# A change to a kernel

A Trainium2 kernel in raw Bass. Each change is traced through the code before it is run; then its result is given, and at the end why.

## The inputs

From the reference program:

~~~python
D_MODEL = 1024
BATCH = 1
SEQ = 256
DEPTH = 1
POOL_WINDOWS = (2, 4, 8, 16)
POOL_WIDTH = D_MODEL // 2
POOL_GROUP = POOL_WIDTH // len(POOL_WINDOWS)
HEAD_DIM = 64
N_HEADS = (D_MODEL // 2) // HEAD_DIM
N_KV_HEADS = 2
ATTN_WIDTH = N_HEADS * HEAD_DIM
KV_WIDTH = N_KV_HEADS * HEAD_DIM
WINDOW = 128
BLOCK = 128
ROPE_THETA = 500000.0
ROT_DIM = HEAD_DIM // 4
MIX_WIDTH = POOL_WIDTH + ATTN_WIDTH
IN_WIDTH = POOL_WIDTH + ATTN_WIDTH + 2 * KV_WIDTH
D_FF = 2816
EPS = 1e-6
NEG_INF = -1e30
CHUNK = 64
Q_BLOCK = 128
N_MEM = 256
SSD_HEADS = 16
SSD_HEAD_DIM = 64
SSD_D_INNER = SSD_HEADS * SSD_HEAD_DIM
SSD_GROUPS = 4
SSD_STATE = 128
SSD_CONV = 4
SSD_XBC = SSD_D_INNER + 2 * SSD_GROUPS * SSD_STATE
MLA_HEADS = 16
MLA_Q_RANK = 384
MLA_KV_RANK = 256
MLA_NOPE = 64
MLA_ROPE = 32
MLA_V = 64
ROPE_THETA_2 = 10000.0
MIX_WIDTH_2 = SSD_D_INNER + MLA_HEADS * MLA_V
IN_SSD = SSD_D_INNER + SSD_XBC + SSD_HEADS
IN_MLA = MLA_Q_RANK + MLA_KV_RANK + MLA_ROPE
MEM_HEADS = 4
def setup_inputs(seed=0):
    out = dict(first_inputs(seed))
    for name, value in second_inputs(seed + 1).items():
        if name != "x":
            out[name + "_2"] = value
    return out
def setup_inputs(seed=0):
    import zlib
    import numpy as np
    out = dict(_drawn_inputs(seed))
    spreads = {}
    factors = {'sinks': 5.391,
     'ffn2_post': 3.181,
     'norm_mix_w_2': 4.384,
     'ssd_conv_b_2': 8.0,
     'ssd_norm_w_2': 6.729,
     'mla_q_norm_w_2': 8.0,
     'mla_kv_norm_w_2': 8.0,
     'norm_memx_w_2': 8.0,
     'norm_mem_w_2': 8.0,
     'norm_ffn_w_2': 6.183,
     'ffn_conv_b_2': 26.319,
     'norm_final_w_2': 22.069,
     'ssd_d_2': 24.293}
    for name, (base, spread) in spreads.items():
        noise = np.random.default_rng([zlib.crc32(name.encode()), seed]).standard_normal(out[name].shape)
        drawn = base * np.exp(spread * noise) if base else spread * noise
        out[name] = __import__('jax').numpy.asarray(drawn.astype(out[name].dtype))
    for name, factor in factors.items():
        out[name] = (out[name] * factor).astype(out[name].dtype)
    return out
~~~

## The kernel

This version passes the check below. Parts that the changes do not touch are left out, as marked.

~~~python
from contextlib import ExitStack
import numpy as np
import concourse.bass as bass
from concourse import mybir
F32 = mybir.dt.float32
F32R = mybir.dt.float32r
BF16 = mybir.dt.bfloat16
I32 = mybir.dt.int32
ACT = mybir.ActivationFunctionType
ALU = mybir.AluOpType
AX = mybir.AxisListType
P = 128
TT = 2
S = TT * P
# ... lines 15 to 23 left out
SH, SP_, SG, SN = 16, 64, 4, 128
# ... lines 25 to 61 left out
WINDOWS = [(0, (0, 1, 2, 3)), (0, (4, 5, 6, 7)), (1, (0, 1)), (1, (2, 3)), (1, (4, 5)), (1, (6, 7))]
# ... lines 63 to 70 left out
    ROWS[_name] = (_tile, _at[_tile], _k)
    _at[_tile] += _k
ROW_TILES = [_at[0], _at[1], 128, 48]
COL_AT = [0, ROW_TILES[0], ROW_TILES[0] + ROW_TILES[1], ROW_TILES[0] + ROW_TILES[1] + 128]
NCOLS = COL_AT[3] + 48
COL_F0 = NCOLS
FCONV = COL_AT[2]
GAIN = {"f0": "ffn1_pre", "win": "mix_pre", "wa": "g_attn", "wp": "g_pool", "f1": "ffn2_pre", "in2": "norm_mix_w_2",
        "out_ssd": "ssd_norm_w_2", "mla": "mla_q_norm_w_2", "mk": "norm_mem_w_2", "mq": "norm_memx_w_2",
        "f2": "norm_ffn_w_2"}
def col(name):
    if name == "ffn1_pre":
        return COL_F0
    t, r, _ = ROWS[name]
# ... lines 85 to 91 stand in the diff
    c[:, C_ID:C_ID + P] = np.eye(P)
    c[:, C_TRI:C_TRI + P] = i[:, None] <= i[None, :]
    c[:, C_GT:C_GT + P] = i[:, None] > i[None, :]
    t = np.arange(S)
    for g, w in enumerate(POOL_WINDOWS):
        m = ((t[:, None] <= t[None, :]) & (t[:, None] > t[None, :] - w)) / np.minimum(t + 1, w)[None, :]
        m = m - np.eye(S)
        at = C_BAND + g * 384
        c[:, at:at + S] = m[:P]
        c[:, at + S:at + 384] = m[P:, P:]
    c[:, C_MASK:C_MASK + P] = np.where(i[None, :] > i[:, None], 0.0, NEG)
    c[:, C_MASK + P:C_MASK + 2 * P] = np.where(i[None, :] <= i[:, None], 0.0, NEG)
# ... lines 104 to 109 stand in the diff
        q[t, :, t * P:t * P + 64] = 1.0
        k[t, :, t * P + 64:(t + 1) * P] = NEG
    return c, np.stack([q, k]).reshape(2, 2, MH * S)
def two_blocks(nc, a, consts, mla_rows, out):
    with ExitStack() as ctx:
        def sb(name, shape, dt=F32):
            return ctx.enter_context(nc.sbuf_tensor(name, shape, dt))
        def sem(name):
            return ctx.enter_context(nc.semaphore(name))
        raw = [sb(f"raw{i}", [P, UW]) for i in range(RING)]
        w_hi = [sb(f"w_hi{i}", [P, UW], F32R) for i in range(RING)]
        w_lo = [sb(f"w_lo{i}", [P, UW], F32R) for i in range(RING)]
        X = sb("X", [P, TT, D])
        xs = sb("xs", [P, TT, D])
# ... lines 124 to 130 left out
        cst = sb("cst", [P, C_N])
        cols = sb("cols", [P, NCOLS + KT])
        rows_f0 = sb("rows_f0", [KT, P])
        ident_bf = sb("ident_bf", [P, P], BF16)
        mask_bf = sb("mask_bf", [P, 2 * P], BF16)
# ... lines 136 to 145 left out
        NA = TT * NFREQ
        ang = sb("ang", [P, 2, TT, NFREQ])
        turns = sb("turns", [P, 2, TT, NFREQ])
        trig = sb("trig", [P, 2, TT, NFREQ])
        sink_row = sb("sink_row", [P, HEADS])
        neg_sinks = sb("neg_sinks", [P, HEADS])
        (mx1, neg1, arg1, sexp1, sum1, den1, rec1) = (sb(n, [P, TT * HEADS]) for n in (
            "mx1", "neg1", "arg1", "sexp1", "sum1", "den1", "rec1"))
        head_rows = sb("head_rows", [P, 3, SH])
        mx = sb("mx", [P, TT, 4])
        neg_max = sb("neg_max", [P, 2, TT, 4])
        p_sum = sb("p_sum", [P, 2, TT, 4])
        rec = sb("rec", [P, 2, TT, 4])
        conv_now = sb("conv_now", [P, 8, 2])
        k_rope = sb("k_rope", [P, TT, ROPE])
        sm = sb("sm", [P, 12, TT * SH])
        with ExitStack() as under_arena:
            under_arena.enter_context(nc.sbuf_tensor("below_spare", [P, 10592], F32))
# ... lines 164 to 169 stand in the diff
            if len(dims) == 2:
                return v.rearrange("p (a b) -> p a b", a=dims[0])
            if len(dims) == 3:
                return v.rearrange("p (a b c) -> p a b c", a=dims[0], b=dims[1])
            return v
        rows = view(0, 4, P)
        act_in = view(0, TT, 512)
        conv_y = view(1024, 4, S)
        silu_g = view(2048, 2, 256)
        act_s = view(2560, 2, 256)
        z1 = view(0, TT, 1280)
        qT1 = view(2560, 4, S)
        kT1 = view(3584, S)
        dT = view(3840, 4, S)
        pool_y = view(4864, TT, PW)
        o1 = view(5888, TT, PW)
        prob1 = [view(6912 + i * 512, 512) for i in range(2)]
        probT1 = [view(at, 512) for at in (7936, 9728)]
        w_pool_sb = view(8704, 4, P)
        pool_scale = view(9216, 512)
        zg = view(0, TT, D)
        tail = view(2048, TT, TAILW)
        xbcT = view(3424, 16, S)
        xbc_in = [view(7520 + i * 1024, TT, 512) for i in range(2)]
# ... lines 194 to 203 stand in the diff
        o2 = view(7520, TT, D)
        k_tok = view(9568, TT, MH, QK)
        v_tok = view(12640, TT, MH * MV)
        kT2 = view(14688, MH, S)
        kT3 = view(4096, KT, S)
        v3 = view(6144, TT, D)
        qT3 = view(8192, KT, S)
        o3 = view(10240, TT, D)
        PROB = {"mla": (4448, 9568, 1536), "mem": (12288, 14336, 1024)}
        def prob(gi):
            at, _, n = PROB[GROUPS[gi][0]]
            return view(at + gi % 2 * n, n)
        def prob_T(gi):
            _, at, n = PROB[GROUPS[gi][0]]
            return view(at + gi % 2 * n, n)
        ps = ctx.enter_context(nc.psum_tensor("ps", [P, 8, 512], F32))
        dn = ps[:, 4:8, :].rearrange("p (t h) n -> p t (h n)", t=TT)
        y_banks = ps[:, 6:8, :].rearrange("p b n -> p (b n)")
        sums_of = lambda name: ssq_mla if name == "mla" else ssq
        factors_of = lambda name: rstd_mla if name == "mla" else rstd
        def banks(b, n):
            return ps[:, b:b + n, :].rearrange("p b n -> p (b n)")
# ... lines 226 to 231 stand in the diff
        def bh(ap, n):
            return ap.unsqueeze(1).broadcast_to([ap.shape[0], n] + list(ap.shape[1:]))
        weights_in = [sem(f"weights_in{i}") for i in range(RING)]
        (rounded, resid, unit_used) = map(sem, ("rounded", "resid", "unit_used"))
        x_in = [sem(f"x_in{t}") for t in range(TT)]
        (small_in, pos_in, ident_in, rows_in, gain_in, mem_in, mask_rows_in, out_written) = map(sem, (
            "small_in", "pos_in", "ident_in", "rows_in", "gain_in", "mem_in", "mask_rows_in", "out_written"))
        (cols_ps, cols_ready, consts_bf, half_ready, exp_warm) = map(sem, (
            "cols_ps", "cols_ready", "consts_bf", "half_ready", "exp_warm"))
        (ang_ready, trig_ready) = map(sem, ("ang_ready", "trig_ready"))
        (ssq_done, rstd_done, scaled, xt_ps, xt_hi, xt_lo) = map(sem, (
            "ssq_done", "rstd_done", "scaled", "xt_ps", "xt_hi", "xt_lo"))
        (gu_ps, silu_done, s_ready, hT_ps, hT_hi_done, hT_lo_done) = map(sem, (
            "gu_ps", "silu_done", "s_ready", "hT_ps", "hT_hi_done", "hT_lo_done"))
        (end_hT_ps, end_hT_hi, end_hT_lo, half_done) = map(sem, (
            "end_hT_ps", "end_hT_hi", "end_hT_lo", "half_done"))
        (first_rounded, first_resid) = map(sem, ("first_rounded", "first_resid"))
        (u_ready, uT_ps, taps_ready, tap2, tap1, tap0, conv_silu, conv_s) = map(sem, (
            "u_ready", "uT_ps", "taps_ready", "tap2", "tap1", "tap0", "conv_silu", "conv_s"))
        (post_ssq_done, post_sum_done, post_rstd_done, post_t, x_half, x_ready) = map(sem, (
            "post_ssq_done", "post_sum_done", "post_rstd_done", "post_t", "x_half", "x_ready"))
        (z1_act, z1_dve, pool_half, dT_ps, dT_ready, pool_ps, pool_ready) = map(sem, (
            "z1_act", "z1_dve", "pool_half", "dT_ps", "dT_ready", "pool_ps", "pool_ready"))
        (rope1_done, qT1_ps, kT1_ps, qT1_ready, kT1_ready) = map(sem, (
            "rope1_done", "qT1_ps", "kT1_ps", "qT1_ready", "kT1_ready"))
        (sc1_ps, neg1_ready, p1_ready, arg1_ready, sexp1_ready, pT1_ps, pT1_act, pT1_dve, o1_ps, o1_ready) = map(sem, (
            "sc1_ps", "neg1_ready", "p1_ready", "arg1_ready", "sexp1_ready", "pT1_ps", "pT1_act", "pT1_dve", "o1_ps",
            "o1_ready"))
        (wa_factor0, wa_scaled0) = map(sem, ("wa_factor0", "wa_scaled0"))
        (sc_ps, negm_ready, p_ready, pT_ps, pT_ready, o_ps, o_ready) = map(sem, (
# ... lines 262 to 267 stand in the diff
        (xs_ps, xs_tok_ready, xdt_ready, skip_ready, xd_end_ready, steps_ready, dm_ps, dm_exp, dm_masked, y_ps,
         off_ps, y_ready) = map(sem, ("xs_ps", "xs_tok_ready", "xdt_ready", "skip_ready", "xd_end_ready",
                                      "steps_ready", "dm_ps", "dm_exp", "dm_masked", "y_ps", "off_ps", "y_ready"))
        (q2_act, q2_dve, kv_ps, kv_act, kv_dve, k_rope_done, k_rope_spread, rope2_done, mT_ps, mT_act,
         mT_dve) = map(sem, ("q2_act", "q2_dve", "kv_ps", "kv_act", "kv_dve", "k_rope_done",
                             "k_rope_spread", "rope2_done", "mT_ps", "mT_act", "mT_dve"))
        (m_act, m_dve, m3_ps, m3_act, m3_dve) = map(sem, ("m_act", "m_dve", "m3_ps", "m3_act", "m3_dve"))
        (act_step, dve_step, pool_step) = map(sem, ("act_step", "dve_step", "pool_step"))
        def kt_of(name):
            parts = dict(NORMS)[name]
            return -(-sum(parts) // P) if parts else KT
        def kts(name, k=0):
            i = NIDX[name]
            return sum(kt_of(n) * (TT if n in BY_TILE else 1) for n, _ in NORMS[:i]) + k
# ... lines 282 to 297 left out
        def heads_of(w, v):
            t, heads = WINDOWS[w]
            return v[:, t * HEADS + heads[0]:t * HEADS + heads[-1] + 1]
# ... lines 301 to 330 left out
        block = ctx.enter_context(nc.Block())
# ... lines 332 to 411 left out
        def _(act):
# ... lines 413 to 417 left out
            act.dma_start(cst[:, 0:P], consts[:, 0:P]).then_inc(ident_in, 16)
            act.dma_start(rows_f0[:, :], a["ffn1_pre"][0].rearrange("(r n) -> r n", n=P)).then_inc(ident_in, 16)
            def split(k, c=0):
# ... lines 421 to 426 left out
                act.activation(w_hi[HOME[k]][:, 0:n], raw[k % RING][:, 0:n], ACT.Copy).then_inc(rounded, 1)
            def split_first():
                act.wait_ge(weights_in[0], 32)
                act.activation(w_hi[0][:, 0:UW // 2], raw[0][:, 0:UW // 2], ACT.Copy).then_inc(first_rounded, 1)
                act.activation(w_hi[0][:, UW // 2:UW], raw[0][:, UW // 2:UW], ACT.Copy).then_inc(rounded, 1)
# ... lines 432 to 452 left out
            def turned(name, first, n):
                parts = dict(NORMS)[name]
                for k in range(first, first + n):
                    act.wait_ge(xt_ps, kts(name, min(k // 2 * 2 + 2, kt_of(name))))
                    src = ps[:, TURN_BANK[name] + k // 2, k % 2 * S:k % 2 * S + S]
                    if parts:
                        g = col(GAIN[name]) + k
                        act.activation(xT_hi[:, SLOT0.get(name, 0) + k, :], src, ACT.Copy,
                                       scale=cols[:, g:g + 1]).then_inc(xt_hi, 1)
                    else:
                        act.activation(xT_hi[:, k, :], src, ACT.Copy).then_inc(xt_hi, 1)
# ... lines 464 to 466 left out
            def turned_tile(name, t):
                for k in range(KT):
# ... lines 469 to 471 left out
                    act.activation(xT_hi[:, k, t * P:t * P + P], turn_at(name, t, k), ACT.Copy,
# ... lines 473 to 498 left out
            def chunk(f, conv, k, c, peeled):
# ... lines 500 to 506 left out
                for t in range(TT):
# ... lines 508 to 511 left out
                    if conv:
                        act.activation(act_in[:, t, :], ps[:, t, :], ACT.Copy, scale=rstd[:, t, 0:1]).then_inc(u_ready, 1)
# ... lines 514 to 521 left out
                if conv:
# ... lines 523 to 534 left out
                    act.activation(hT_hi[:, :, :], act_s[:, :, :], ACT.Copy).then_inc(hT_hi_done, 1)
                elif peeled == NCH - 1:
                    for t in range(TT):
                        act.wait_ge(end_hT_ps, TT * f + t + 1)
                        act.activation(hT_half(hT_hi, t), hT_half(ps[:, 2, :].rearrange("p (q n) -> p q n", q=2), t),
                                       ACT.Copy).then_inc(end_hT_hi, 1)
                else:
                    act.wait_ge(hT_ps, j + (hT_n(fc) + 1))
                    act.activation(hT_hi[:, :, :].rearrange("p a b -> p (a b)"), ps[:, 2, :],
                                   ACT.Copy).then_inc(hT_hi_done, 1)
            def feed_forward(f, conv):
                name = f"f{f}"
                u = U0[name]
                if f == 0:
                    act.wait_ge(cols_ps, 1)
                    act.activation(cols[:, COL_F0:COL_F0 + KT], ps[:, 3, 0:KT], ACT.Copy).then_inc(cols_ready, 1)
# ... lines 551 to 565 left out
                if f == 0:
                    act.wait_ge(cols_ps, 2)
                    act.activation(cols[:, 0:NCOLS], ps[:, 3, 0:NCOLS], ACT.Copy).then_inc(cols_ready, 1)
# ... lines 569 to 575 left out
            def exps(gi):
# ... lines 577 to 582 left out
                for t in range(TT):
                    act.wait_ge(negm_ready, 2 * gi + t + 1)
                    n = nk[t] * P
                    for h in range(hg):
                        last = act.activation(prob(gi)[:, at:at + n], banks(0, 3)[:, at:at + n], ACT.Exp,
# ... lines 588 to 604 left out
            def z1_tile0(c, w, bank):
# ... lines 606 to 609 left out
                act.activation(dst, src, ACT.Copy, scale=rstd[:, 0, 0:1]).then_inc(z1_act, 1)
            def window_exps(w):
# ... lines 612 to 614 left out
                t, heads = WINDOWS[w]
                n = (t + 1) * P
                for i, h in enumerate(heads):
                    c = t * HEADS + h
                    last = act.activation(prob1[w % 2][:, i * n:i * n + n], ps[:, w % 2, i * n:i * n + n], ACT.Exp,
                                          bias=neg1[:, c:c + 1], scale=HD ** -0.5, accum_out=sum1[:, c:c + 1])
                last.then_inc(p1_ready, 1)
            def window_pT(w):
# ... lines 623 to 625 left out
                act.activation(probT1[w % 2][:, :], ps[:, 2 + w % 2, :], ACT.Copy).then_inc(pT1_act, 1)
            def sink_exps(t):
                act.wait_ge(arg1_ready, 2 if t == 0 else 6)
                c = t * HEADS
                act.activation(sexp1[:, c:c + HEADS], arg1[:, c:c + HEADS], ACT.Exp).then_inc(sexp1_ready, 1)
# ... lines 631 to 633 left out
            def wa_turned(t):
                act.wait_ge(xt_ps, kts("wa", 4 * t + 4))
                for k in range(4):
                    g = col("g_attn") + k
                    act.activation(xT_hi[:, k, t * P:t * P + P], wa_at(t, k), ACT.Copy,
# ... lines 639 to 648 left out
            act.activation(qT1[:, :, :].rearrange("p a b -> p (a b)"), banks(6, 2), ACT.Copy).then_inc(qT1_ready, 1)
            act.activation(rec1[:, 0:1], neg_half[:, 0:1], ACT.Exp).then_inc(exp_warm, 1)
# ... lines 651 to 669 left out
            act.activation(dT[:, :, :].rearrange("p a b -> p (a b)"), banks(0, 2), ACT.Copy).then_inc(dT_ready, 1)
# ... lines 671 to 685 left out
            for n in range(5):
# ... lines 687 to 690 left out
                if n < 4:
                    if n >= 2:
                        act.wait_ge(xbT_ps, n - 1)
                    act.activation(xbc_in[n % 2][:, 0, :], ps[:, b, :], ACT.Copy,
                                   scale=rstd[:, 0, 0:1]).then_inc(in2_act, 1)
                else:
                    act.activation(tail[:, 0, 0:512], ps[:, b, :], ACT.Copy,
# ... lines 698 to 714 left out
            act.activation(tail[:, 0, 512:TAILW], ps[:, IN2_BANKS[5], 0:TAILW - 512], ACT.Copy,
# ... lines 716 to 719 left out
            act.activation(sm[:, 2, :], sm[:, 1, :], ACT.Exp)
            act.activation(sm[:, 3, 0:SH], head_rows[:, 1, :], ACT.Exp).then_inc(dt_exp, 1)
            act.wait_ge(xs_ps, 1)
            for t in range(TT):
                act.activation(xs_tok[:, t, :], dn[:, t, :], ACT.Copy).then_inc(xs_tok_ready, 1)
            split(u + 14)
            def z_out(n):
                c, b = IN2_CHUNKS[n], IN2_BANKS[n]
                act.wait_ge(unit_used, in2_unit0(n) + 2)
                for t in range(TT):
                    last = act.activation(zg[:, t, 512 * c:512 * c + 512], ps[:, b + t, :], ACT.Copy,
                                          scale=rstd[:, t, 0:1])
                last.then_inc(in2_act, 1)
            def decay_exp(i):
                act.wait_ge(dm_ps, i + 1)
                if i >= 2:
                    act.wait_ge(y_ps, i - 1)
                act.activation(decay[i % 2][:, :, :].rearrange("p a b -> p (a b)"), ps[:, i % 2, :],
                               ACT.Exp).then_inc(dm_exp, 1)
            act.wait_ge(in2_dve, 6)
            squares("mla")
# ... lines 741 to 747 stand in the diff
            split(U0["qup"] + 1)
            for i in range(3, 6):
                decay_exp(i)
            z_out(7)
            decay_exp(6)
            decay_exp(7)
            turned("mla", 0, 5)
            split(U0["qup"] + 2)
            for t in range(TT):
                act.activation(zg[:, t, :], zg[:, t, :], ACT.Silu).then_inc(zs_ready, 1)
            rstd_is("mla")
            for i in range(3):
                if i:
                    split(U0["qup"] + i + 2)
# ... lines 762 to 766 left out
                act.activation(q_tok[:, 0, :, :].rearrange("p a b -> p (a b)")[:, 512 * i:512 * i + 512],
                               ps[:, 2 * i, :], ACT.Copy, scale=rstd_mla[:, 0, 0:1]).then_inc(q2_act, 1)
            for s in range(4):
# ... lines 770 to 776 left out
                act.activation(k_tok[:, 0, 4 * s:4 * s + 4, 0:NOPE], kv[:, :, 0:NOPE], ACT.Copy, scale=rstd_mla[:, 0, 1:2])
                act.activation(v_tok[:, 0, 256 * s:256 * s + 256].rearrange("p (h n) -> p h n", h=4), kv[:, :, NOPE:],
                               ACT.Copy, scale=rstd_mla[:, 0, 1:2]).then_inc(kv_act, 1)
            turned("out_ssd", 0, KT)
            for j in range(0, 16, 2):
                act.wait_ge(mT_ps, j + 1)
                dst = kT2 if j < 8 else qT2
                act.activation(dst[0:QK, 2 * (j % 8):2 * (j % 8) + 2, :], ps[0:QK, (j + 4) % 8, :].rearrange("p (a b) -> p a b", a=2),
                               ACT.Copy).then_inc(mT_act, 1)
# ... lines 786 to 793 left out
            act.activation(kT3[:, 0:4, :].rearrange("p a b -> p (a b)"), banks(0, 2), ACT.Copy).then_inc(m3_act, 1)
# ... lines 795 to 798 left out
            act.activation(v3[:, 0, :], dn[:, 0, :], ACT.Copy).then_inc(m_act, 1)
            dense("mq", 4)
            act.wait_ge(unit_used, END["mq"])
            act.activation(qT3[:, 0:4, :].rearrange("p a b -> p (a b)"), banks(0, 2), ACT.Copy).then_inc(m3_act, 1)
# ... lines 803 to 808 left out
        def _(pool):
# ... lines 810 to 839 left out
            pool.dma_start(cst[:, P:C_N], consts[:, P:C_N]).then_inc(small_in, 16)
# ... lines 841 to 853 left out
            for i, name in enumerate(["ssd_dt_bias_2", "ssd_a_log_2", "ssd_d_2"]):
                pool.dma_start(head_rows[:, i, :], a[name][0].partition_broadcast(P)).then_inc(small_in, 16)
            pool.dma_start(w_pool_sb[:, :, :], a["w_pool"][0].rearrange("g c d -> c g d")).then_inc(small_in, 16)
            pool.dma_start(pool_scale[:, :], a["pool_scale"][0].partition_broadcast(P)).then_inc(small_in, 16)
            load_gain(0)
            post("f0")
            norm("win")
            for t in range(TT):
                pool.wait_ge(ssq_done, parts_done("wa") - 1 + t)
                link(nc.gpsimd.tensor_scalar(rstd[:, t, 0:1], ssq[:, t, 0:1], EPS, None, ALU.add))
                nc.gpsimd.tensor_tensor(rstd[:, t, 0:1], rstd[:, t, 0:1], neg_half[:, 0:1],
                                        ALU.pow).then_inc(rstd_done if t else wa_factor0, 1)
            norm("wp")
            post("wout")
# ... lines 868 to 881 stand in the diff
                nc.gpsimd.tensor_tensor(v, v, bc(head_rows[:, 2, :], SP_), ALU.mult).then_inc(skip_ready, 1)
            for i in range(4):
                step_rows(i)
            pool.wait_ge(xdt_ready, 1)
            pool.wait_ge(cum_exp, 1)
            nc.gpsimd.tensor_tensor(xd_end[:, :].rearrange("p (h n) -> p h n", h=SH),
                                    xdt[:, 0, :].rearrange("p (h n) -> p h n", h=SH),
                                    bc(sm[:, 8, 0:SH], SP_), ALU.mult).then_inc(xd_end_ready, 1)
            skip(0)
            for i in range(4, 8):
                step_rows(i)
            skip(1)
            norm("mla")
            norm("out_ssd")
            pool.wait_ge(k_rope_done, 1)
            for t in range(TT):
                nc.gpsimd.tensor_copy(k_tok[:, t, :, NOPE:QK], bh(k_rope[:, t, :], MH)).then_inc(k_rope_spread, 1)
# ... lines 899 to 902 left out
            both = lambda i: trig[:, i, :, n1:NFREQ].unsqueeze(2).broadcast_to([P, TT, MH, n2])
# ... lines 904 to 909 left out
            TTp(h1, t4[0], t4[1], ALU.subtract)
# ... lines 911 to 929 left out
        def _(dve):
# ... lines 931 to 935 left out
            TTn = nc.vector.tensor_tensor
            STT = nc.vector.scalar_tensor_tensor
            def scale_rows(dst, src, factor):
                return nc.vector.tensor_scalar(dst, src, factor, None, ALU.mult)
            def split(k, c=0):
# ... lines 941 to 944 left out
                TTn(w_lo[HOME[k]][:, 0:n], raw[k % RING][:, 0:n], w_hi[HOME[k]][:, 0:n].bitcast(F32),
                    ALU.subtract).then_inc(resid, 1)
            def split_first():
                dve.wait_ge(first_rounded, 1)
                TTn(w_lo[0][:, 0:UW // 2], raw[0][:, 0:UW // 2], w_hi[0][:, 0:UW // 2].bitcast(F32),
                    ALU.subtract).then_inc(first_resid, 1)
                dve.wait_ge(rounded, 1)
                TTn(w_lo[0][:, UW // 2:UW], raw[0][:, UW // 2:UW], w_hi[0][:, UW // 2:UW].bitcast(F32),
                    ALU.subtract).then_inc(resid, 1)
# ... lines 954 to 967 left out
            def turned(name, first, n):
                parts = dict(NORMS)[name]
                for k in range(first, first + n):
# ... lines 971 to 974 left out
                    if parts:
                        g = col(GAIN[name]) + k
                        STT(out=xT_lo[:, slot, :], in0=src, scalar=cols[:, g:g + 1], in1=hi, op0=ALU.mult,
                            op1=ALU.subtract).then_inc(xt_lo, 1)
                    else:
                        TTn(xT_lo[:, k, :], src, hi, ALU.subtract).then_inc(xt_lo, 1)
# ... lines 981 to 983 left out
            def turned_tile(name, t, first=0, n=KT):
                for k in range(first, first + n):
# ... lines 986 to 988 left out
                    STT(out=xT_lo[:, k, t * P:t * P + P], in0=turn_at(name, t, k), scalar=cols[:, g:g + 1],
                        in1=xT_hi[:, k, t * P:t * P + P].bitcast(F32), op0=ALU.mult, op1=ALU.subtract).then_inc(xt_lo, 1)
            def times_gain(name, t):
                i = POST.index(name)
                for h in range(2):
                    n = 4 * i + 2 * t + h + 1
                    dve.wait_ge(post_ssq_done, n)
                    if h:
                        STT(out=post_ssq[:, t:t + 1], in0=half_ssq[:, t, 0:1], scalar=EPS * POST_SCALE[name] ** 2,
                            in1=half_ssq[:, t, 1:2], op0=ALU.add, op1=ALU.add).then_inc(post_sum_done, 1)
                    c = slice(512 * h, 512 * h + 512)
                    TTn(xs[:, t, c], ps[:, 4 + 2 * t + h, :], gain_row[:, c], ALU.mult).then_inc(post_t, 1)
            def into_x(name, t):
# ... lines 1002 to 1004 left out
                for h in range(2):
                    c = slice(512 * h, 512 * h + 512)
                    STT(out=X[:, t, c], in0=xs[:, t, c], scalar=post_rstd[:, t:t + 1], in1=X[:, t, c], op0=ALU.mult,
# ... lines 1008 to 1017 left out
            def add_to_x(name):
                dve.wait_ge(unit_used, END[name])
                for t in range(TT):
                    TTn(X[:, t, :], dn[:, t, :], X[:, t, :], ALU.add).then_inc(x_ready, 1)
            def add_tile(name, t):
                for h in range(2):
                    half_is_done(dve, name, t, h)
                    c = slice(512 * h, 512 * h + 512)
                    TTn(X[:, t, c], dn[:, t, c], X[:, t, c], ALU.add).then_inc(x_ready if h else x_half, 1)
            def chunk(f, conv, k, c, peeled):
# ... lines 1028 to 1034 left out
                if not conv:
                    for t in range(TT):
                        dve.wait_ge(silu_done, 2 * j + (2 * fc + t + 1))
                        STT(out=act_s[:, t, :], in0=ps[:, t, FC:2 * FC], scalar=rstd[:, t, 0:1], in1=silu_g[:, t, :],
# ... lines 1039 to 1045 left out
                if conv:
                    n = fc - 2 * NCH
                    for tap, first_done in ((1, tap2), (0, tap1)):
                        back = 2 - tap
                        for q in range(4):
                            dve.wait_ge(first_done, 4 * j + (4 * n + (q // 2 * 2 + 1 if tap == 1 else q) + 1))
                            src = ps[:, 2 + q // 2, q % 2 * S:q % 2 * S + S]
                            STT(out=conv_y[:, q, back:S], in0=src[:, 0:S - back],
# ... lines 1054 to 1056 left out
                    TTn(act_s[:, :, :], silu_g[:, :, :], conv_y[:, 2:4, :], ALU.mult).then_inc(conv_s, 1)
                    dve.wait_ge(hT_hi_done, j + (hT_n(fc) + 1))
                    TTn(hT_lo[:, :, :], act_s[:, :, :], hT_hi[:, :, :].bitcast(F32), ALU.subtract).then_inc(hT_lo_done, 1)
                elif peeled == NCH - 1:
                    for t in range(TT):
                        dve.wait_ge(end_hT_hi, TT * f + t + 1)
                        TTn(hT_half(hT_lo, t), hT_half(ps[:, 2, :].rearrange("p (q n) -> p q n", q=2), t),
                            hT_half(hT_hi, t).bitcast(F32), ALU.subtract).then_inc(end_hT_lo, 1)
                else:
                    dve.wait_ge(hT_hi_done, j + (hT_n(fc) + 1))
                    TTn(hT_lo[:, :, :].rearrange("p a b -> p (a b)"), ps[:, 2, :],
                        hT_hi[:, :, :].rearrange("p a b -> p (a b)").bitcast(F32), ALU.subtract).then_inc(hT_lo_done, 1)
            n1 = ROT1 // 2
            def angles():
                dve.wait_ge(small_in, 16 * 7)
                nc.vector.tensor_copy(ident_bf[:, :], ident)
                nc.vector.tensor_copy(mask_bf[:, :], cst[:, C_MASK:C_MASK + 2 * P]).then_inc(consts_bf, 1)
# ... lines 1074 to 1076 left out
                for half in range(2):
                    for b, (lo, n) in enumerate(((0, n1), (n1, ROT2 // 2))):
                        last = TTn(ang[:, half, :, lo:lo + n], bc(pos_f[:, b, :], n),
                                   bh(cst[:, C_FREQ + lo:C_FREQ + lo + n], TT), ALU.mult)
                link(last)
                flat = lambda v: v.rearrange("p a b c -> p (a b c)")
                NA = TT * NFREQ
                for half in range(2):
                    last = nc.vector.tensor_scalar(flat(turns[:, :, :, :])[:, half * NA:half * NA + NA],
                                                   flat(ang[:, :, :, :])[:, half * NA:half * NA + NA],
                                                   float(1 / (2 * np.pi)), 0.25 * half, ALU.mult, ALU.add)
# ... lines 1088 to 1092 left out
                c2 = float(np.float32(np.round((2 * np.pi - c1) * 2 ** 21) / 2 ** 21))
                for part in (c1, c2, 2 * np.pi - c1 - c2):
                    link(STT(out=flat(ang[:, :, :, :]), in0=flat(turns[:, :, :, :]), scalar=-float(part),
                             in1=flat(ang[:, :, :, :]), op0=ALU.mult, op1=ALU.add))
                link(nc.vector.tensor_scalar(flat(ang[:, :, :, :])[:, NA:2 * NA], flat(ang[:, :, :, :])[:, NA:2 * NA],
                                             float(np.pi / 2), None, ALU.add))
# ... lines 1099 to 1140 left out
            def attn_out(gi):
# ... lines 1142 to 1146 left out
                for t in range(TT):
                    last = TTn(dst[:, t, g * hg * dv:(g + 1) * hg * dv].rearrange("p (h n) -> p h n", h=hg),
                               o_at(t, hg * dv).rearrange("p (h n) -> p h n", h=hg),
                               bc(rec[:, b, t, 0:hg], dv), ALU.mult)
                last.then_inc(o_ready, 1)
            def side_add(i):
                dve.wait_ge(unit_used, U0["out_ssd"] + i + 1)
                c = slice(256 * i, 256 * i + 256)
                if i < 3:
                    TTn(X[:, :, c], ps[:, 7, :].rearrange("p (t n) -> p t n", t=TT), X[:, :, c], ALU.add).then_inc(side_added, 1)
                else:
                    for t in range(TT):
                        TTn(X[:, t, c], ps[:, 7, t * 256:t * 256 + 256], X[:, t, c], ALU.add).then_inc(x_ready, 1)
# ... lines 1160 to 1171 left out
            def rope(dst, src, half, sin, cos, tmp):
                (d1, d2), (s1, s2) = dst, src
                TTn(tmp[0], s1, cos, ALU.mult)
                TTn(tmp[1], s2, sin, ALU.mult)
                TTn(tmp[2], s2, cos, ALU.mult)
                link(TTn(tmp[3], s1, sin, ALU.mult))
                TTn(d1, tmp[0], tmp[1], ALU.subtract)
                return TTn(d2, tmp[2], tmp[3], ALU.add)
# ... lines 1180 to 1189 left out
            def window_max(w):
                dve.wait_ge(sc1_ps, w + 1)
                t, heads = WINDOWS[w]
                link(nc.vector.tensor_reduce(heads_of(w, mx1), ps[:, w % 2, :].rearrange("p (h n) -> p h n", h=len(heads)),
                                             AX.X, ALU.max))
                STT(out=heads_of(w, neg1), in0=heads_of(w, mx1), scalar=-HD ** -0.5,
                    in1=neg_sinks[:, heads[0]:heads[-1] + 1], op0=ALU.mult, op1=ALU.min).then_inc(neg1_ready, 1)
                dve.wait_ge(neg1_ready, w + 1)
                TTn(heads_of(w, arg1), sink_row[:, heads[0]:heads[-1] + 1], heads_of(w, neg1), ALU.add).then_inc(arg1_ready, 1)
# ... lines 1199 to 1203 left out
            def window_out(t):
# ... lines 1205 to 1208 left out
                link(TTn(den1[:, c], sum1[:, c], sexp1[:, c], ALU.add))
                link(nc.vector.reciprocal(rec1[:, c], den1[:, c]))
                dve.wait_ge(o1_ps, 6 if t else 2)
                TTn(o1[:, t, :].rearrange("p (h n) -> p h n", h=HEADS), ps[:, 6 + t, :].rearrange("p (h n) -> p h n", h=HEADS),
                    bc(rec1[:, c], HD), ALU.mult).then_inc(o1_ready, 1)
# ... lines 1214 to 1221 left out
            def wa_turned(t):
                for k in range(4):
                    dve.wait_ge(xt_hi, kts("wa", 4 * t + 4))
                    g = col("g_attn") + k
                    STT(out=xT_lo[:, k, t * P:t * P + P], in0=wa_at(t, k), scalar=cols[:, g:g + 1],
                        in1=xT_hi[:, k, t * P:t * P + P].bitcast(F32), op0=ALU.mult, op1=ALU.subtract).then_inc(xt_lo, 1)
# ... lines 1228 to 1263 left out
            for t in range(TT):
                TTn(pool_y[:, t, :], ps[:, t, :], pool_scale[:, :], ALU.mult).then_inc(pool_ready, 1)
# ... lines 1266 to 1273 left out
            def dt_and_x():
                row = lambda i: sm[:, i, :]
                rowt = lambda i: sm[:, i, :].rearrange("p (t h) -> p t h", t=TT)
                dve.wait_ge(in2_act, 5)
                dve.wait_ge(in2_dve, 5)
                link(TTn(rowt(0), tail[:, :, 0:SH], bh(head_rows[:, 0, :], TT), ALU.add))
                link(nc.vector.tensor_scalar(row(1), row(0), -1.0, None, ALU.mult))
                TTn(row(1), row(1), row(0), ALU.min).then_inc(dt_arg, 1)
                link(nc.vector.tensor_scalar(row(6), row(0), 0.0, None, ALU.max))
                split(U0["in2"] + 13)
                dve.wait_ge(dt_exp, 1)
                link(nc.vector.tensor_scalar(row(4), row(2), 2.0, None, ALU.add))
                link(nc.vector.reciprocal(row(4), row(4)))
                link(TTn(row(4), row(4), row(2), ALU.mult))
                link(TTn(row(5), row(4), row(4), ALU.mult))
                link(nc.vector.tensor_scalar(row(9), row(5), 1 / 17, None, ALU.mult))
                for d in (15, 13, 11, 9, 7, 5, 3):
                    link(STT(out=row(9), in0=row(9), scalar=1 / d, in1=row(5), op0=ALU.add, op1=ALU.mult))
                link(STT(out=row(9), in0=row(9), scalar=1.0, in1=row(4), op0=ALU.add, op1=ALU.mult))
                link(STT(out=row(10), in0=row(9), scalar=2.0, in1=row(6), op0=ALU.mult, op1=ALU.add))
# ... lines 1294 to 1299 stand in the diff
                        bc(dtv[:, t, :], SP_), ALU.mult).then_inc(xdt_ready, 1)
            def masked_cb():
                for i, g in enumerate(CB_ORDER):
                    dve.wait_ge(cb_ps, i + 1)
                    TTn(cbm[:, g, 0:2 * P].rearrange("p (a b) -> p a b", a=2), ps[:, g, 0:2 * P].rearrange("p (a b) -> p a b", a=2),
                        bh(tri, 2), ALU.mult)
                    nc.vector.tensor_copy(cbm[:, g, 2 * P:3 * P], ps[:, g, 2 * P:3 * P]).then_inc(cbm_ready, 1)
            rstd_is("in2")
            def conv_taps(m, back):
                for q in range(4):
                    ft = 4 * m + q
                    if back == 1:
                        dve.wait_ge(conv_first, 4 * m + q // 2 * 2 + 2)
                    else:
# ... lines 1314 to 1316 left out
                    STT(out=conv_x[:, q, back:S], in0=src[:, 0:S - back], scalar=cols[:, w:w + 1],
# ... lines 1318 to 1322 left out
                dve.wait_ge(unit_used, in2_unit0(n) + 2)
                if n < 4:
                    if n >= 2:
                        dve.wait_ge(xbT_ps, n - 1)
                    scale_rows(xbc_in[n % 2][:, 1, :], ps[:, b, :], rstd[:, 1, 0:1]).then_inc(in2_dve, 1)
                else:
                    scale_rows(tail[:, 1, 0:512], ps[:, b, :], rstd[:, 1, 0:1]).then_inc(in2_dve, 1)
                if n >= 1:
                    conv_taps(n - 1, 1)
                    if n == 4:
                        split(U0["in2"] + 12)
                    conv_taps(n - 1, 2)
                    conv_taps(n - 1, 3)
            dve.wait_ge(unit_used, in2_unit0(5) + 1)
# ... lines 1337 to 1348 stand in the diff
            split(U0["qup"])
            decay_mask(2)
            decay_mask(3)
            split(U0["qup"] + 1)
            decay_mask(4)
            dve.wait_ge(y_ps, SG)
            dve.wait_ge(skip_ready, 1)
            TTn(y_ssd[:, 0, :], y_banks[:, :], xs_tok[:, 0, :], ALU.add).then_inc(y0_read, 1)
            decay_mask(5)
            dve.wait_ge(off_ps, 1)
            dve.wait_ge(cum_exp, 1)
            TTn(y_ssd[:, 1, :].rearrange("p (h n) -> p h n", h=SH),
                banks(2, 2).rearrange("p (h n) -> p h n", h=SH),
                bc(sm[:, 8, SH:2 * SH], SP_), ALU.mult).then_inc(off_read, 1)
# ... lines 1363 to 1369 left out
            link(TTn(y_ssd[:, 1, :], y_banks[:, :], y_ssd[:, 1, :], ALU.add))
            link(TTn(y_ssd[:, 1, :], y_ssd[:, 1, :], xs_tok[:, 1, :], ALU.add))
            dve.wait_ge(y0_read, 1)
            for t in range(TT):
                dve.wait_ge(zs_ready, t + 1)
                TTn(y_ssd[:, t, :], y_ssd[:, t, :], zg[:, t, :], ALU.mult).then_inc(y_ready, 1)
# ... lines 1376 to 1379 left out
            sin2, cos2 = trig[:, 0, :, n1:NFREQ], trig[:, 1, :, n1:NFREQ]
# ... lines 1381 to 1441 left out
            for t in range(TT):
                dve.wait_ge(post_rstd_done, 2 * POST.index("final") + t + 1)
                STT(out=xs[:, t, :], in0=X[:, t, :], scalar=post_rstd[:, t:t + 1], in1=gain_row[:, :],
                    op0=ALU.mult, op1=ALU.mult).then_inc(x_ready, 1)
        @block.tensor
        def _(pe):
# ... lines 1448 to 1742 left out
            def window_scores(w):
                if w >= 2:
                    pe.wait_ge(p1_ready, w - 1)
                t, heads = WINDOWS[w]
                n = (t + 1) * P
                pe.matmul(ps[:, w % 2, :].rearrange("p (h n) -> p h n", n=n), ident_bf[:, :],
                          bh(mask_bf[:, 2 * P - n:2 * P], len(heads)), start=True, stop=True)
                for i, h in enumerate(heads):
# ... lines 1751 to 1761 left out
            def window_weighted(w):
                pT1_is(pe, w)
                t, heads = WINDOWS[w]
                for i, h in enumerate(heads):
# ... lines 1766 to 1826 left out
            for g in range(4):
                at = C_BAND + 384 * g
                out_ = ps[:, g // 2, g % 2 * S:g % 2 * S + S]
                pe.matmul(out_, z1[:, 0, g * P:g * P + P], cst[:, at:at + S], start=True, stop=True)
                last = pe.matmul(out_[:, P:S], z1[:, 1, g * P:g * P + P], cst[:, at + S:at + S + P], start=False, stop=True,
# ... lines 1832 to 1887 left out
            for t in range(TT):
                for ft in range(8):
                    last = pe.transpose(dn[:, t, ft * P:ft * P + P], xbcT[:, ft, t * P:t * P + P], ident)
            last.then_inc(xs_ps, 1)
            for t in range(TT):
                z_part(6, 1, t, range(4))
            pe.wait_ge(in2_act, 6)
            pe.wait_ge(in2_dve, 6)
            for g in CB_ORDER:
                if g == 0:
                    pe.wait_ge(in2_act, 7)
                for i, (s_, l_) in enumerate(((0, 0), (1, 1), (0, 1))):
                    last = pe.matmul(ps[:, g, i * P:i * P + P], xbcT[:, 8 + g, s_ * P:s_ * P + P],
                                     xbcT[:, 12 + g, l_ * P:l_ * P + P], start=True, stop=True)
# ... lines 1902 to 1919 stand in the diff
                pe.wait_ge(dm_masked, i + 1)
                if i == SG:
                    pe.wait_ge(y0_read, 1)
                for h in range(4):
                    at = (4 * g + h) * SP_
                    last = pe.matmul(y_banks[:, at:at + SP_], decay[i % 2][:, h, :], xdt[:, t, at:at + SP_],
                                     start=True, stop=True)
                last.then_inc(y_ps, 1)
            def state_out():
                pe.wait_ge(xd_end_ready, 1)
                pe.wait_ge(cum_exp, 1)
                for g_ in range(SG):
                    last = pe.matmul(banks(2, 2)[:, g_ * 256:g_ * 256 + 256], cbm[:, g_, 2 * P:3 * P],
                                     xd_end[:, g_ * 256:g_ * 256 + 256], start=True, stop=True)
                last.then_inc(off_ps, 1)
# ... lines 1935 to 2024 left out
def kernel(**inputs):
# ... lines 2026 to 2029 left out
    for name in _NAMES:
        v = np.ascontiguousarray(inputs[name])
# ... lines 2032 to 2041 left out
~~~

## The check

Each version is built for the chip and then run in the instruction-level simulator with its race detector on. The run must end, and the outputs must be finite and agree with the reference within bounds. A version can fail by a data race, a semaphore race, a deadlock, NaN or inf, wrong values, a read of memory that it has not written, or a refusal by the build. The simulator fills memory that was never written with NaN and refuses most reads of bytes that still belong to an earlier tile. The race detector takes semaphore waits and drains, with what follows from them, as order. Queue order serves between TensorE's matmuls and transposes, except in the row-tile case below; on another engine it does not order a compute instruction's write after an earlier compute instruction's read, whatever the distance. It also counts as data races, when nothing orders them, two engines on one PSUM bank and 32-partition quadrant, reads included; two matmuls from different row tiles of one tiling mode into one bank and quadrant; and two Pool instructions in which different Q7 cores both read or both write the same 16 partitions, the cores being counted from each operand's start partition. A wait on an engine's compute instruction covers its earlier compute instructions. Most reads of SBUF or PSUM bytes last written under another tensor's name are refused, padding included.

## Change 1, to the kernel above

~~~diff
--- before.py
+++ after.py
@@ -85,7 +85,8 @@
     return COL_AT[t] + r
 C_ID, C_TRI, C_GT, C_BAND, C_MASK, C_FREQ = 0, 128, 256, 384, 384 + 4 * 384, 384 + 4 * 384 + 256
 NFREQ = ROT1 // 2 + ROT2 // 2
-C_N = C_FREQ + NFREQ
+C_HEAD = C_FREQ + NFREQ
+C_N = C_HEAD + SH
 def constants():
     c = np.zeros((P, C_N), np.float32)
     i = np.arange(P)
@@ -104,6 +105,7 @@
     f1 = THETA1 ** (-np.arange(0, ROT1, 2) / ROT1)
     f2 = 1.0 / (THETA2 ** (np.arange(0, ROT2, 2) / ROT2))
     c[:, C_FREQ:C_FREQ + NFREQ] = np.concatenate([f1, f2])[None, :]
+    c[:, C_HEAD:C_N] = i[:, None] % 32 == np.arange(SH)[None, :]
     q = np.zeros((2, MH, S), np.float32)
     k = np.zeros((2, MH, S), np.float32)
     for t in range(TT):
@@ -164,6 +166,14 @@
             for i in range(2):
                 w_hi.append(under_arena.enter_context(nc.sbuf_tensor(f"spare_hi{i}", [P, UW], F32R)))
                 w_lo.append(under_arena.enter_context(nc.sbuf_tensor(f"spare_lo{i}", [P, UW], F32R)))
+        with ExitStack() as under_arena:
+            under_arena.enter_context(nc.sbuf_tensor("below_cum", [P, 11616], F32))
+            cum_rhs = under_arena.enter_context(nc.sbuf_tensor("cum_rhs", [P, SH, P], F32R))
+            under_arena.enter_context(nc.sbuf_tensor("below_cumT", [P, 2816], F32))
+            cumT_hi = under_arena.enter_context(nc.sbuf_tensor("cumT_hi", [P, TT, P], F32R))
+            under_arena.enter_context(nc.sbuf_tensor("below_cum_r", [P, 1536], F32))
+            cum_r = under_arena.enter_context(nc.sbuf_tensor("cum_r", [P, TT, P], F32R))
+            cum_l = under_arena.enter_context(nc.sbuf_tensor("cum_l", [P, TT, P], F32R))
         arena = sb("arena", [P, 18784])
         def view(at, *dims):
             v = arena[:, at:at + int(np.prod(dims))]
@@ -194,10 +204,10 @@
         xs_tok = view(7520, TT, D)
         conv_x = view(9568, 4, S)
         xdt = view(9568, TT, D)
-        steps = view(11616, SH, P)
         decay = [view(13664 + i * 512, 4, P) for i in range(2)]
         cbm = view(14688, SG, 3 * P)
         y_ssd = view(16224, TT, D)
+        adt_cols = view(16224, TT, 4, 32)
         qT2 = view(0, MH, S)
         rope_tmp = [view(512 * i, TT, MH, ROT2 // 2) for i in range(4)]
         q_tok = view(4448, TT, MH, QK)
@@ -226,6 +236,7 @@
         ident = cst[:, C_ID:C_ID + P]
         tri = cst[:, C_TRI:C_TRI + P]
         later = cst[:, C_GT:C_GT + P]
+        heads = cst[:, C_HEAD:C_HEAD + SH]
         ident_n = lambda n: cst[0:n, C_ID:C_ID + n]
         def bc(ap, n):
             return ap.unsqueeze(ap.ndim).broadcast_to(list(ap.shape) + [n])
@@ -262,6 +273,7 @@
             "sc_ps", "negm_ready", "p_ready", "pT_ps", "pT_ready", "o_ps", "o_ready"))
         (in2_act, in2_dve, xbT_ps, conv_first, conv_tap, xbc_ready) = map(sem, (
             "in2_act", "in2_dve", "xbT_ps", "conv_first", "conv_tap", "xbc_ready"))
+        (cum_ones, cumT_ready, cumT_act, cumT_dve) = map(sem, ("cum_ones", "cumT_ready", "cumT_act", "cumT_dve"))
         (dt_arg, dt_exp, adt_ready, dt_ready, cum_ps, cum_exp, cb_ps, cbm_ready) = map(sem, (
             "dt_arg", "dt_exp", "adt_ready", "dt_ready", "cum_ps", "cum_exp", "cb_ps", "cbm_ready"))
         (off_read, side_added, y0_read, zs_ready) = map(sem, ("off_read", "side_added", "y0_read", "zs_ready"))
@@ -741,7 +753,13 @@
             z_out(6)
             split(U0["qup"])
             act.wait_ge(cum_ps, 1)
-            act.activation(sm[:, 8, :], ps[:, 3, 384:416], ACT.Exp).then_inc(cum_exp, 1)
+            act.activation(cumT_hi[:, :, :], ps[:, 6, 0:S].rearrange("p (a b) -> p a b", a=TT),
+                           ACT.Copy).then_inc(cumT_ready, 1)
+            act.wait_ge(cumT_ready, 1)
+            act.wait_ge(cum_ones, 3)
+            act.activation(cum_r[0:32, :, :], cumT_hi[0:32, :, :].bitcast(F32), ACT.Copy).then_inc(cumT_act, 1)
+            act.activation(cum_l[64:96, :, :], cumT_hi[64:96, :, :].bitcast(F32), ACT.Copy).then_inc(cumT_act, 1)
+            act.activation(sm[:, 8, :], ps[:, 7, 0:2 * SH], ACT.Exp).then_inc(cum_exp, 1)
             decay_exp(0)
             decay_exp(1)
             decay_exp(2)
@@ -868,14 +886,19 @@
             norm("f1")
             post("f1")
             norm("in2")
-            pool.wait_ge(adt_ready, 1)
-            adt = sm[:, 7, :].rearrange("p (t h) -> p t h", t=TT)
+            nc.gpsimd.memset(adt_cols[:, :, :, :], 0.0).then_inc(cum_ones, 1)
+            pool.wait_ge(cum_ones, 1)
+            nc.gpsimd.memset(cum_r[64:128, :, :].bitcast(F32), 1.0).then_inc(cum_ones, 1)
+            pool.wait_ge(cum_ones, 2)
+            nc.gpsimd.memset(cum_l[0:64, :, :].bitcast(F32), 1.0).then_inc(cum_ones, 1)
+            pool.wait_ge(cumT_act, 2)
+            pool.wait_ge(cumT_dve, 2)
             def step_rows(i):
                 if i >= 4:
                     pool.wait_ge(dm_ps, i - 3)
                 t, g = i // SG, i % SG
-                nc.gpsimd.tensor_tensor(steps[:, 4 * g:4 * g + 4, :], bh(tri, 4), bc(adt[:, t, 4 * g:4 * g + 4], P),
-                                        ALU.mult).then_inc(steps_ready, 1)
+                nc.gpsimd.tensor_tensor(cum_rhs[:, 4 * g:4 * g + 4, :], bh(cum_r[:, t, :].bitcast(F32), 4),
+                                        bc(heads[:, 4 * g:4 * g + 4], P), ALU.mult).then_inc(steps_ready, 1)
             def skip(t):
                 pool.wait_ge(xs_tok_ready, t + 1)
                 v = xs_tok[:, t, :].rearrange("p (h n) -> p h n", h=SH)
@@ -1294,6 +1317,12 @@
                 dtv = rowt(10)
                 STT(out=rowt(7), in0=dtv, scalar=-1.0, in1=bh(sm[:, 3, 0:SH], TT), op0=ALU.mult,
                     op1=ALU.mult).then_inc(adt_ready, 1)
+                dve.wait_ge(adt_ready, 1)
+                dve.wait_ge(cum_ones, 1)
+                for b, sign in ((0, 1.0), (2, -1.0)):
+                    for i in range(2):
+                        nc.vector.tensor_scalar(adt_cols[:, :, b + i, 0:SH], rowt(7), sign, None,
+                                                ALU.mult).then_inc(adt_ready, 1)
                 for t in range(TT):
                     dve.wait_ge(xs_tok_ready, t + 1)
                     TTn(xdt[:, t, :].rearrange("p (h n) -> p h n", h=SH), dn[:, t, :].rearrange("p (h n) -> p h n", h=SH),
@@ -1337,12 +1366,17 @@
             scale_rows(tail[:, 1, 512:TAILW], ps[:, IN2_BANKS[5] + 1, 0:TAILW - 512], rstd[:, 1, 0:1]).then_inc(in2_dve, 1)
             dt_and_x()
             masked_cb()
+            dve.wait_ge(cumT_ready, 1)
+            dve.wait_ge(cum_ones, 3)
+            for at, to in ((32, cum_r), (96, cum_l)):
+                TTn(to[at:at + 32, :, :], ps[at:at + 32, 6, 0:S].rearrange("p (a b) -> p a b", a=TT),
+                    cumT_hi[at:at + 32, :, :].bitcast(F32), ALU.subtract).then_inc(cumT_dve, 1)
             split(U0["in2"] + 14)
             def decay_mask(i):
                 t, g = i // SG, i % SG
                 dve.wait_ge(dm_exp, i + 1)
-                TTn(decay[i % 2][:, :, :], decay[i % 2][:, :, :], bh(cbm[:, g, t * P:t * P + P], 4),
-                    ALU.mult).then_inc(dm_masked, 1)
+                STT(out=decay[i % 2][:, :, :], in0=decay[i % 2][:, :, :], scalar=1.0,
+                    in1=bh(cbm[:, g, t * P:t * P + P], 4), op0=ALU.min, op1=ALU.mult).then_inc(dm_masked, 1)
             dve.wait_ge(cbm_ready, SG)
             decay_mask(0)
             decay_mask(1)
@@ -1902,18 +1936,23 @@
                 last.then_inc(cb_ps, 1)
             pe.wait_ge(xs_tok_ready, 2)
             pe.wait_ge(xdt_ready, 2)
+            pe.wait_ge(adt_ready, 5)
+            for t in range(TT):
+                pe.matmul(ps[:, 6, t * P:t * P + P], adt_cols[:, t, :, :].rearrange("p a b -> p (a b)"), tri,
+                          start=True, stop=True)
+            pe.matmul(ps[:, 7, 0:SH], later, sm[:, 7, 0:SH], start=True, stop=True)
+            pe.matmul(ps[:, 7, SH:2 * SH], tri, sm[:, 7, SH:2 * SH], start=True, stop=True).then_inc(cum_ps, 1)
             z1_piece(0)
             z1_piece(1)
-            pe.wait_ge(adt_ready, 1)
+            pe.wait_ge(cumT_act, 2)
+            pe.wait_ge(cumT_dve, 2)
             pe.wait_ge(cbm_ready, 4)
-            pe.matmul(ps[:, 3, 384:400], later, sm[:, 7, 0:SH], start=True, stop=True)
-            pe.matmul(ps[:, 3, 400:416], tri, sm[:, 7, SH:2 * SH], start=True, stop=True).then_inc(cum_ps, 1)
             def decay_sums(i):
                 t, g = i // SG, i % SG
                 pe.wait_ge(steps_ready, i + 1)
                 if i >= 2:
                     pe.wait_ge(dm_exp, i - 1)
-                pe.matmul(ps[:, i % 2, :], later, steps[:, 4 * g:4 * g + 4, :].rearrange("p a b -> p (a b)"),
+                pe.matmul(ps[:, i % 2, :], cum_l[:, t, :], cum_rhs[:, 4 * g:4 * g + 4, :].rearrange("p a b -> p (a b)"),
                           start=True, stop=True).then_inc(dm_ps, 1)
             def decay_out(i):
                 t, g = i // SG, i % SG
~~~

### Trace

1. Hunks in order.
 - C_HEAD/C_N: `cst` grows by SH=16 columns. Row i of the new block is 1 at column i%32 where i%32 is below 16, and zero elsewhere.
 - New under-arena tensors: cum_rhs, cumT_hi, cum_r, cum_l. `steps` goes and `adt_cols` at 16224 is new.
 - `heads` view and semaphores cum_ones, cumT_ready, cumT_act, cumT_dve.
 - ACT: cumT_hi from bank 6, two row copies, sm row 8 now from bank 7.
 - Pool: three memsets; step_rows builds cum_rhs.
 - DVE: four adt_cols writes, two residuals from bank 6, `decay_mask` gains a min with 1.0.
 - PE: cumulative matmuls move to banks 6 and 7, ahead of z1_piece; `decay_sums` uses cum_l and cum_rhs.

2. Placement. 11616+2048=13664; +2816=16480; cumT_hi ends at 16736; +1536=18272; cum_r ends at 18528 and cum_l at 18784, the arena's end. `cum_rhs` lies exactly where `steps` lay. adt_cols (2*4*32=256) covers 16224..16480, just after cbm (14688+1536=16224). cumT_hi lies in y_ssd (16224..18272); cum_r and cum_l lie past y_ssd. `cst` grows 64 bytes per partition.

3. Names and first reads. cum_r: rows 0-31 ACT, 32-63 DVE, 64-127 Pool memset. cum_l: 0-63 memset, 64-95 ACT, 96-127 DVE. All 128 rows are written under their own names before Pool reads cum_r and PE reads cum_l, since both engines wait for cumT_act 2 and cumT_dve 2, and ACT and DVE each waited for cum_ones 3. adt_cols is zeroed whole, then columns 0..15 of each of four blocks are filled, so columns 16..31 are zero rather than unwritten.

4. Does the algebra hold? Matmul with tri gives row b*32+h = ±sum of adt over k<=l, positive in blocks 0,1 and negative in 2,3. cum_rhs[k,h,l] = cum_r[k,l]*(k%32==h). The product with cum_l gives hi(l)+lo(l)-hi(s)-lo(s) = cum(l)-cum(s). The removed form summed k>s and k<=l, the same for s<=l. For example, s=3, l=5 leaves k=4,5 both ways. The hi/lo split keeps the F32R rounding from costing much.

5. What of s>l? adt is negative, so cum(l)-cum(s) is positive and can be large. ACT takes Exp of it with no clamp before. For a sum over 88 the value is +inf in `decay`. The new line has `scalar=1.0 ... op0=ALU.min, op1=ALU.mult`: min(inf,1)=1, and for the diagonal blocks cbm was multiplied by tri, so 1*0=0. No inf*0 arises. The magnitude depends on ssd_a_log_2 and ssd_dt_bias_2, whose draws are not printed; inf in an intermediate is possible, but it does not reach the outputs.

6. Counts. adt_ready: 1 from the STT, then 2 blocks x 2 = 4 more, total 5; PE waits 5. DVE itself waits adt_ready 1 before reading row 7. cum_ones runs 1,2,3, all by Pool. cumT_ready 1, cumT_act 2, cumT_dve 2. Each semaphore has a single incrementing engine. cum_exp still gets 1, cum_ps still 1.

7. Q7 cores. `cum_r[64:128]` starts at partition 64, so core 0 serves partitions 64-79, unlike the full-width memset before it. `pool.wait_ge(cum_ones, 1)` and `(cum_ones, 2)` separate it from both neighbours. The later read of cum_r is behind cumT_act, which follows ACT's cum_ones 3 wait. The Trainium skill's GPSIMD page requires such a semaphore wait where a Pool instruction reads partitions that a different core wrote; for the read of cum_r it is present.

8. PSUM. Banks 4-7 hold `dn` until xs_tok and xdt are read; PE waits xs_tok_ready 2 and xdt_ready 2 before bank 6 is written. ACT reads bank 6, and DVE waits cumT_ready before reading it, so the two reads do not meet. ACT's next PSUM read is bank 7. decay_out(0) writes bank 6 only after dm_masked 1, which follows DVE's residual reads in program order and, through dm_exp, ACT's reads. That settles both banks against decay_out. z1_piece's banks are in left-out lines, but chunk 7's result stays alive across decay_out(0..3), which fill banks 6 and 7, so it cannot sit there.

9. Can a cycle arise? DVE now waits cumT_ready before `split(U0["in2"] + 14)`. cumT_ready needs cum_ps, which PE issues before z1_piece and after adt_ready 5, xdt_ready 2 and CB. CB for g=0 waits in2_act 7, from z_out(6), ahead of ACT's cum_ps wait. ACT's split of qup needs a ring slot from an earlier unit; the old order already required that before decay_exp(0). Unit 13 was split by DVE inside dt_and_x. DVE's masked_cb needs only cb_ps. cum_ones 1 is posted by Pool right after norm("in2"). No printed cycle.

10. Early memsets. They run after norm("in2") with no other wait, and 16224..18784 overlaps spare_hi1 and spare_lo1, if UW is 2048. Matmuls of f1 are behind the in2 statistics through X. Whether an in2 unit has a home in a spare is set in left-out HOME lines.

11. Reuse afterwards. y_ssd overwrites adt_cols and cumT_hi after y_ps, which is past the matmul and past PE's cumT waits. k_tok and v_tok take cum_rhs's place as they took `steps`; kT2 takes cum_r and cum_l after the SSD part. `steps_ready` with i>=4 still waits dm_ps i-3: i=4 waits 1, i=7 waits 4, so each quarter is read before refill.

12. Operands. TensorE pairs F32R with F32R in decay_sums, 512 columns, one bank. DVE's residuals have one PSUM and one SBUF input, starting at 32 or 96. Pool touches SBUF only. The bitcast-F32 memsets of 1.0 feed an F32R operand; 1.0 is exact. The Trainium skill does not say that the build checks such a producer.

13. Weighing. No certain fault is found. Overflow in Exp above the diagonal is the main danger: it would be reported as inf on the way, if intermediates are checked. Riskiest new access: DVE's bank-6 residual read, closed by `dve.wait_ge(cumT_ready, 1)` and, towards decay_out, dm_masked. The forecast is a pass, with E as the nearest failure.

Verdict before the run: it passes the check (chance of passing: 60 in 100).

### Result

The version produced NaN or inf.

~~~text
NonfiniteError: dt.float32@ps_set:[[4096, 128], [1, 512]]_acted has 8205 nonfinite elements, 12.51983642578125%
~~~

## Trying a fix

Steps 5 and 13 already name this fault. The message's 8205 nonfinite elements, 12.52% of 128 by 512, are one `decay_exp` output read from `ps`; the simulator rejects them at ACT's Exp, before `decay_mask` can apply its min. The exponent must therefore be bounded before Exp.

~~~diff
--- before.py
+++ after.py
@@ -1953,6 +1953,8 @@
                 if i >= 2:
                     pe.wait_ge(dm_exp, i - 1)
+                pe.matmul(ps[:, i % 2, :].rearrange("p (h n) -> p h n", n=P), mask_bf[:, P:2 * P],
+                          bh(ident_bf[:, :], 4), start=True, stop=True)
                 pe.matmul(ps[:, i % 2, :], cum_l[:, t, :], cum_rhs[:, 4 * g:4 * g + 4, :].rearrange("p a b -> p (a b)"),
-                          start=True, stop=True).then_inc(dm_ps, 1)
+                          start=False, stop=True).then_inc(dm_ps, 1)
             def decay_out(i):
                 t, g = i // SG, i % SG
~~~

The second half of `mask_bf`, transposed by the product with `ident_bf`, puts NEG where s>l and exact zero elsewhere; the differences then accumulate onto it, so Exp sees nothing large and positive. Both matmuls follow the existing waits, and counts and space stay the same. `window_scores` already starts a bank with a bfloat16 mask. The remaining risks are the value of NEG, which is left out, and a later fault of change 1 in reused space or in accuracy. Chance of passing: 82 in 100.

The patched version stopped with an error in the simulator.

~~~text
RuntimeError: I-4597: start=False matmul into ps outside an open accumulation group in that PSUM bank (none started, already stopped, or the data belongs to another group): missing start=True?
~~~

### A second try, on top of the first

The run stopped before an output could be compared. The cause of the first try stands; its patch broke a rule on accumulation groups. I-4597 is likely the added `start=False` matmul: the bfloat16 mask matmul before it had `stop=True`, so the group in that bank of `ps` was already stopped. The printed pairs written so accumulate F32 data, this one F32R data. Which of the message's three reasons held is not certain, so the repair should need no group. It must bound each difference before Exp. With `Relu` at scale -1, ACT gets max(-x, 0) from PSUM, and Exp at scale -1 then gives exp(min(x, 0)), at most 1. `cbm` still zeroes s>l. Waiting on DVE for a clamp in PSUM would tie ACT to DVE's order in left-out lines; ACT alone does not.

~~~diff
--- before.py
+++ after.py
@@ -275,4 +275,5 @@
             "in2_act", "in2_dve", "xbT_ps", "conv_first", "conv_tap", "xbc_ready"))
         (cum_ones, cumT_ready, cumT_act, cumT_dve) = map(sem, ("cum_ones", "cumT_ready", "cumT_act", "cumT_dve"))
+        dm_clamped = sem("dm_clamped")
         (dt_arg, dt_exp, adt_ready, dt_ready, cum_ps, cum_exp, cb_ps, cbm_ready) = map(sem, (
             "dt_arg", "dt_exp", "adt_ready", "dt_ready", "cum_ps", "cum_exp", "cb_ps", "cbm_ready"))
@@ -747,6 +748,8 @@
                 if i >= 2:
                     act.wait_ge(y_ps, i - 1)
-                act.activation(decay[i % 2][:, :, :].rearrange("p a b -> p (a b)"), ps[:, i % 2, :],
-                               ACT.Exp).then_inc(dm_exp, 1)
+                flat_decay = decay[i % 2][:, :, :].rearrange("p a b -> p (a b)")
+                act.activation(flat_decay, ps[:, i % 2, :], ACT.Relu, scale=-1.0).then_inc(dm_clamped, 1)
+                act.wait_ge(dm_clamped, i + 1)
+                act.activation(flat_decay, flat_decay, ACT.Exp, scale=-1.0).then_inc(dm_exp, 1)
             act.wait_ge(in2_dve, 6)
             squares("mla")
@@ -1953,8 +1956,6 @@
                 if i >= 2:
                     pe.wait_ge(dm_exp, i - 1)
-                pe.matmul(ps[:, i % 2, :].rearrange("p (h n) -> p h n", n=P), mask_bf[:, P:2 * P],
-                          bh(ident_bf[:, :], 4), start=True, stop=True)
                 pe.matmul(ps[:, i % 2, :], cum_l[:, t, :], cum_rhs[:, 4 * g:4 * g + 4, :].rearrange("p a b -> p (a b)"),
-                          start=False, stop=True).then_inc(dm_ps, 1)
+                          start=True, stop=True).then_inc(dm_ps, 1)
             def decay_out(i):
                 t, g = i // SG, i % SG
~~~

Exp now receives only values at or below zero, so `decay` stays within 0 and 1. `dm_clamped` rises once per call and orders Relu's write before Exp's read; `dm_exp` covers both, so PE's reuse of the bank stays safe, and `y_ps` still precedes the first write to `decay`. No group remains. Risks are one more semaphore, the simulator's handling of Relu, and hidden faults of change 1 later in the run. Chance of passing: 84 in 100.

The patched version passed the check.

The run confirms that bounding the exponent before Exp cures the fault for the check; it was not run on a chip. The patch adds one more activation and a wait per block, and leaves the min in `decay_mask` with nothing to do. It does not show which reason stopped the first try. Of "The printed pairs written so accumulate F32 data", neither is printed whole: the end of the second matmul of the `z1` pair is left out, and so is the second matmul of `window_scores`. The first matmul of the `z1` pair also has `stop=True`, and the kernel with that pair passes, but its second matmul has `skip_group_check=True` in a left-out line, which the patch's matmul lacks, so the pair does not speak against that flag as the cause of I-4597, as the second try supposed. The last patch is not without groups either: each matmul with `start=True, stop=True` is a group of one, and what is gone is the matmul that adds to an earlier one.

## Why change 1 failed

The check lists "NaN or inf" among its failures, and the first run shows that this covers an activation's result on the way, not only the outputs. Before the change, the product of `later` with `steps` summed adt over k>s and k<=l. For s>l that sum is empty, so the exponent was 0 and Exp gave 1.

By the code's arithmetic, min(inf,1)=1 times the zero from `tri` gives 0.

On a chip. Only the checker objects to this; by the code and the pages no harm to the result on a chip follows (not run).

The trace in hindsight. Step 5 reached the mechanism and then dismissed it: "inf in an intermediate is possible, but it does not reach the outputs". It followed only the output values, although the check lists "NaN or inf" as a failure of its own, besides the demand that the outputs be finite. Step 13 repeated the doubt as "if intermediates are checked" and still forecast a pass.

The size of adt was left open because the draws are not printed. The printed lines still pointed to the risk. The new form sums up to 127 terms of one sign where the old sum was empty, and the added `ALU.min` with 1.0 suggests that Exp was expected to exceed 1. Exceeding 88 needs a mean of only about 0.7 per step over the longest run.

In step 8, the claim that chunk 7's result lies outside banks 6 and 7 was inferred from the printed order, since the banks of `z1_piece` stand in left-out lines. The patched version passed with the same banks.

To carry over. When a masked exponential of a difference replaces a sum that was empty in the masked half, check the sign and size of the exponent there before the Exp. A min or zero mask applied after it leaves the inf for a checker that inspects intermediates.
